# Two-layer modulated trunk with gated feed-forward, convolution and attention

A Trainium2 kernel in Tile, and a series of changes to it. Each change is traced through the code, then its result is given.

The kernel carries a latent and a context stream of 256 tokens each through two layers of modulated norms and gated feed-forward blocks, with a convolution in the first layer and attention with a sink in the second. Weight blocks arrive by DMA into `rawp` (2 slots) and are split into a high and a low F32R tile in `hip` and `lop` (4 slots each); `mm3` then adds three TensorE products into PSUM. `load` splits a whole block, while `load_half(0)` and `load_half(1)`, the tokens `L0` and `h0`, split it in two steps. The attention part runs under `tc.manual_schedule(engines=MS)`, where the token string `SEQ3` gives the order of the work on every engine. Tile adds the waits between engines and hands a slot to a new tile once the earlier tile's accesses are finished.

## The inputs

The reference program's inputs, by name, type and shape:

~~~text
x: float32 [1, 256, 1024]
c: float32 [1, 1024]
ctx: float32 [1, 256, 1024]
c_ctx: float32 [1024]
norm_g: float32 [2, 3, 1024]
ada_w: float32 [2, 1024, 9216]
ada_b: float32 [2, 9216]
ffn1_wi: float32 [2, 1024, 5632]
ffn1_wo: float32 [2, 2816, 1024]
ffn2_wi: float32 [2, 1024, 5632]
ffn2_wo: float32 [2, 2816, 1024]
conv_pw1_w: float32 [1, 1024, 2048]
conv_pw1_b: float32 [1, 2048]
conv_dw_w: float32 [1, 31, 1024]
conv_dw_b: float32 [1, 1024]
conv_ln_g: float32 [1, 1024]
conv_ln_b: float32 [1, 1024]
conv_pw2_w: float32 [1, 1024, 1024]
conv_pw2_b: float32 [1, 1024]
attn_w_qkv: float32 [1, 1024, 1536]
attn_w_o: float32 [1, 1024, 1024]
attn_sink: float32 [1, 16]
final_g: float32 [1024]
~~~

## The kernel

This version passes the check below. Parts that the changes do not touch are left out, as marked.

~~~python
from contextlib import ExitStack
from itertools import chain
import numpy as np
import concourse.bass as bass
import concourse.tile as tile
from concourse import mybir
from concourse.masks import make_identity
from concourse._compat import with_exitstack
F32 = mybir.dt.float32
F32R = mybir.dt.float32r
BF16 = mybir.dt.bfloat16
AF = mybir.ActivationFunctionType
ALU = mybir.AluOpType
P = 128
D = 1024
CT = D // P
T = 256
NFF = 22
GROUPS = ((0, 8), (8, 15), (15, 22))
CW = 31
UW = T + CW - 1
EPS = 1e-6
NEG = -1.0e30
HP = 400
LNF = (9, 3)
# ... lines 26 to 36 left out
        "T404 n6 F712 v1 v1 v1 o4 v1 n7 o6 F412 o7 v1 z3 v1 v1")
SEQ3 = ("T406 U T401 T504 V I4 T503 J4 M0 M1 K0 M2 I5 T607 J5 K1 M3 K2 M4 I6 K3 T707 J6 M5 K4 M6 I7 K5 x008 J7 r M7 "
        "K6 K7 L0 x008 x104 B a0 a1 b0 a2 b1 a3 b2 x104 h0 a4 b3 a5 b4 x108 a6 b5 a7 b6 b7 e0 x208 E0 e1 L0 x208 E1 "
        "x308 h0 x308 E3 t0 A0 e2 L0 x402 A1 X0 x404 N0 E2 h0 x406 A2 X1 x404 N1 E4 C0 L0 x506 A3 X2 x505 N2 C1 h0 "
        "x505 A4 X3 x606 N3 E5 C2 x604 D0 O0 A5 X4 x606 N4 e6 C3 L0 A6 X5 x702 N5 E6 C4 h0 x703 D1 O1 A7 X6 x702 N6 "
        "C5 L0 x703 A8 X7 x703 N7 C6 h0 x703 D2 O2 A9 X8 W00 N8 e7 C7 A10 X9 W01 N9 E7 C8 W02 D3 O3 A11 X10 W10 N10 "
        "C9 L0 W11 A12 X11 W03 N11 C10 h0 W12 D4 O4 A13 X12 W04 N12 C11 f0 W13 A14 X13 W14 N13 C12 W20 D5 O5 A15 X14 "
        "W21 N14 C13 W22 X15 W05 N15 C14 W23 W24 D6 O6 W15 C15 W25 W06 W16 D7 O7 L0 W26 W07 W17 W27 h0 Z0 Z1 Z2 Z3 "
        "Z4 y0 Z5 p0 p1 p2 p3 p4 Z6 L0 y1 p5 p6 Z7 p7 Q w7 R h0 w5")
LP1 = range(8)
LPD = range(8)
KS, KP = 20, 5
LAG = 3
SH = 16
Q = (0, 1)
QP = range(6)
SEQ = ("c1 g00 g10 c1 g20 c2 g01 g11 g21 c1 w12 x00 y00 w1 x01 y01 w5 x10 q0 x11 y10 w2 y11 d0 q1 a0 w1 r0 d1 b0 "
       "s00 r1 V00 s10 V10 h0 u00 R0 R1 u10 w8 n00 a1 o00 n01 s20 b1 o01 V20 h1 n02 u20 m10 a2 o02 m11 b2 h2 s01 "
       "Z01 c1 m12 a3 m20 b3 h3 s11 z11 c2 f4 m21 m22 s21 z21 a4 m30 b4 h4 m31 m32 a5 m40 b5 h5 m41 m42 a6 m50 b6 "
       "h6 L4 m51 m52 a7 m60 b7 h7 m61 m62 m70 m71 m72")
NQ = 34
AH = (2, 2, 2, 3)
FIN = ((0, 0), (2, 0), (4, 0), (6, 0))
NFF0 = 3
PC = (5, 6, 7)
HALF = 4
PH = 2
CH = P // PH
TQ = T // PH
J = (CW - 2 + PH) // PH + 1
UQ = TQ + J - 1
UN = {2: 16, 4: 12}[PH]
NU = PH * J // UN
MS = {getattr(mybir.EngineType, e) for e in ("SP", "PE", "Pool", "Activation", "DVE")}
LAT = slice(0, T)
CTX = slice(T, 2 * T)
SL = (LAT, CTX)
O_ADAB = 0
O_NG = O_ADAB + 144
O_PW1B = O_NG + 48
O_DWW = O_PW1B + 16
O_DWB = O_DWW + CT * CW
O_LNG = O_DWB + 8
O_LNB = O_LNG + 8
O_PW2B = O_LNB + 8
O_FG = O_PW2B + 8
O_CC = O_FG + 8
O_DWBP = O_CC + 16
N_PAR = O_DWBP + len(PC) * PH
@with_exitstack
def trunk(ctx, tc, a, out):
    nc = tc.nc
    const = ctx.enter_context(tc.tile_pool(name="const", bufs=1))
    rawp = ctx.enter_context(tc.tile_pool(name="rawp", bufs=2))
    hip = ctx.enter_context(tc.tile_pool(name="hip", bufs=4))
    lop = ctx.enter_context(tc.tile_pool(name="lop", bufs=4))
    adap = ctx.enter_context(tc.tile_pool(name="adap", bufs=3))
    work = ctx.enter_context(tc.tile_pool(name="work", bufs=2))
    small = ctx.enter_context(tc.tile_pool(name="small", bufs=2))
    hp = ctx.enter_context(tc.tile_pool(name="hp", bufs=1))
    mp = ctx.enter_context(tc.tile_pool(name="mp", bufs=1))
    ps = ctx.enter_context(tc.tile_pool(name="ps", bufs=5, space=bass.MemoryType.PSUM))
    pv = ctx.enter_context(tc.tile_pool(name="pv", bufs=1, space=bass.MemoryType.PSUM))
    pn = ctx.enter_context(tc.tile_pool(name="pn", bufs=2, space=bass.MemoryType.PSUM))
    par = const.tile([P, N_PAR], F32, name="par")
    X = const.tile([P, CT, 2 * T], F32, name="X")
    HB = hp.tile([P, CT * 2 * T + 64], F32R, name="HH")
    LB = hp.tile([P, CT * 2 * T + 64], F32R, name="HL")
    def rows(o):
        return [v[:, o:o + CT * 2 * T].rearrange("p (c t) -> p c t", c=CT) for v in (HB, LB, HB.bitcast(F32))]
    HH, HL, HHf = rows(0)
    srow = const.tile([P, 2, D], F32, name="srow")
    junk = const.tile([P, D], BF16, name="junk")
    ident = const.tile([P, P], F32, name="ident")
    onesr = const.tile([P, P], F32R, name="onesr")
    ones = onesr.bitcast(F32)
    k1024 = const.tile([P, 1], F32, name="k1024")
    epsk = const.tile([P, 1], F32, name="epsk")
    nhalf = const.tile([P, 4], F32, name="nhalf")
    scol = const.tile([P, CT, 32], F32, name="scol")
    cols = [const.tile([P, 72, 2], F32, name=f"cols{l}") for l in range(2)]
    sink = const.tile([P, 16], F32, name="sink")
    sink8 = const.tile([P, 16], F32, name="sink8")
# ... lines 120 to 126 left out
    def pcol(off, i):
        return par[:, off + i:off + i + 1]
# ... lines 129 to 131 left out
    def by_kt(t):
        return t.rearrange("p (q z n) -> p z q n", q=2, z=2)
    def fetch(n):
        while len(raws) < min(n, len(stream)):
            ap, sz, eng = stream[len(raws)]
            raw = rawp.tile([P, 2048], F32, tag="raw", name="raw")
            nc.sync.dma_start(out=raw[:, :sz], in_=ap)
            raws.append(raw)
    def load_half(q):
        i = len(got) if q == 0 else len(got) - 1
        ap, sz, eng = stream[i]
        if q == 0:
            fetch(i + 1)
            got.append((hip.tile([P, 2048], F32R, tag="hi", name="hi"), lop.tile([P, 2048], F32R, tag="lo", name="lo")))
# ... lines 146 to 154 left out
    def load(n):
        while len(got) < min(n, len(stream)):
            i = len(got)
            fetch(i + 1)
            ap, sz, eng = stream[i]
            raw = raws[i]
            raws[i] = None
            hi = hip.tile([P, 2048], F32R, tag="hi", name="hi")
            lo = lop.tile([P, 2048], F32R, tag="lo", name="lo")
            hf = hi.bitcast(F32)
            h = sz // (4 if i >= len(stream) - NQ else 2)
            m = h if eng is nc.vector else sz // 4
            for q in range(0, sz, h):
                w = h
                nc.scalar.activation(out=hi[:, q:q + w], in_=raw[:, q:q + w], func=AF.Copy)
                for z in range(q, q + w, m):
                    e = min(z + m, q + w)
                    eng.tensor_tensor(out=lo[:, z:e], in0=raw[:, z:e], in1=hf[:, z:e], op=ALU.subtract)
            got.append((hi, lo))
    used = [0]
    def block(ahead=2):
        i = used[0]
        used[0] += 1
        load(i + 1 + ahead)
        b = got[i]
        got[i] = None
        return b
    def add(aps, pool=()):
        for k, (ap, sz) in enumerate(aps):
            stream.append((ap, sz, nc.gpsimd if k in pool else nc.vector))
    def add_ffn(l, w, pool):
        aps = []
        for gi, (lo_, hi_) in enumerate(GROUPS):
            aps += [(a[f"wi{w}_{l}"][j], 2048) for j in range(lo_, hi_)]
            aps += [(a[f"wo{w}_{l}_{gi}"][cp], 2 * (hi_ - lo_) * P) for cp in range(4)]
        add(aps, pool)
    EDGE = (0, 1, 2, 30, 31, 32, 33)
    add_ffn(0, 1, tuple(range(4, 30, 2)) + EDGE[3:])
    add([(a["pw1"][i], 2048) for i in range(8)], LP1)
    add([(a["dwd"][k], UN * P) for k in range(NU * len(PC) + 2)], LPD)
    add([(a["pw2"][i], 2048) for i in range(4)], range(4))
    add_ffn(0, 2, range(34))
    add_ffn(1, 1, range(34))
    add([(a["qkv"][i], 2048) for i in range(6)], QP)
    add([(a["wo"][i], 2048) for i in range(4)], range(3))
    add_ffn(1, 2, EDGE[2:])
    def mm3(o, wh, wl, xh, xl, first, last):
        nc.tensor.matmul(o, wh, xh, start=first, stop=False)
        nc.tensor.matmul(o, wh, xl, start=False, stop=False)
        return nc.tensor.matmul(o, wl, xh, start=False, stop=last)
    def split(src, hi, lo, hif):
        i_ = nc.scalar.activation(out=hi, in_=src, func=AF.Copy)
        return i_, nc.vector.tensor_tensor(out=lo, in0=src, in1=hif, op=ALU.subtract)
    todo = [(0, t) for t in range(16, 72)] + [(1, t) for t in range(72)]
    LATONLY = set((1, t) for t in range(40, 72))
    done = [0]
    def ada(n):
        for _ in range(n):
            if done[0] >= len(todo):
                return
            l, t = todo[done[0]]
            done[0] += 1
            wt = adap.tile([P, D], F32, tag="adaw", name="adaw")
            nc.sync.dma_start(out=wt, in_=a[f"adaT{l}"][t])
            for s in range(1 if (l, t) in LATONLY else 2):
                nc.vector.tensor_tensor_reduce(
                    out=junk, in0=wt, in1=srow[:, s, :], scale=1.0, scalar=pcol(O_ADAB, 72 * l + t),
                    op0=ALU.mult, op1=ALU.add, accum_out=cols[l][:, t, s:s + 1])
    def ada_until(l, t):
        while done[0] < len(todo) and todo[done[0]] <= (l, t - 1):
            ada(1)
    accj = const.tile([P, 2 * T], F32, name="accj")
    acc = [accj[:, SL[s]] for s in range(2)]
    def accum(s, c, tail=False):
        if c == 0:
            nc.scalar.activation(out=acc[s], in_=X[:, c, SL[s]], func=AF.Square)
        else:
            sq = work.tile([P, T], F32, tag="sq", name="sq")
# ... lines 233 to 236 left out
    def bcast(cl, dst):
        dg = small.tile([P, 2, P], F32, tag="dg", name="dg")
        for b in range(2):
            nc.vector.tensor_scalar(out=dg[:, b], in0=ident, scalar1=cl[:, b:b + 1], scalar2=None, op0=ALU.mult)
        return nc.tensor.matmul(dst[:, 0:2 * P], ones, dg.rearrange("p b k -> p (b k)"), start=True, stop=True)
    powed = [None]
    def rstd_root(s, sq=None):
        parts = [acc[s]] if sq is None else [acc[s], sq]
        pc = pn.tile([P, 512], F32, tag="pn", name="pn")
        for b in range(2):
            for k, z in enumerate(parts):
                nc.tensor.matmul(pc[:, b:b + 1], z[:, b * P:(b + 1) * P], k1024, start=k == 0, stop=k == len(parts) - 1)
        return root_of(pc)
    def root_of(pc):
        v = small.tile([P, 2], F32, tag="v", name="v")
        nc.vector.tensor_scalar(out=v, in0=pc[:, 0:2], scalar1=EPS, scalar2=None, op0=ALU.add)
        r = small.tile([P, 2], F32, tag="r", name="r")
        powed[0] = nc.gpsimd.tensor_tensor(out=r, in0=v, in1=nhalf[:, 0:2], op=ALU.pow)
        return r
    def rstd(s, sq=None, r=None):
        r = rstd_root(s, sq) if r is None else r
        R = pn.tile([P, 512], F32, tag="pn", name="pn")
        bcast(r, R)
        return R
    coef = {}
    def coefs(l, i):
        if (l, i) not in coef:
            ada_until(l, 24 * i + 16)
            A = small.tile([P, CT, 2], F32, tag="A", name="A")
# ... lines 266 to 272 left out
    def norm(s, l, i, r=None):
        coefs(l, i)
        with tc.high_priority(offset=HP):
            R = rstd(s) if r is None else r
            for c in range(CT):
                modulate(s, c, l, i, R[:, :T])
    def modulate_a(s, c, l, i, R, two=0):
        t2 = work.tile([P, T], F32, tag=("t2", "sq")[two * c % 2], name="t2")
        nc.vector.scalar_tensor_tensor(out=t2, in0=X[:, c, SL[s]], scalar=coef[l, i][:, c, s:s + 1], in1=R,
                                       op0=ALU.mult, op1=ALU.mult)
        sh = cols[l][:, 24 * i + c, s:s + 1]
        normed[1] = nc.scalar.activation(out=HH[:, c, SL[s]], in_=t2, func=AF.Identity, bias=sh, scale=1.0)
        return t2, sh
    def modulate_b(s, c, t2, sh):
        return nc.vector.scalar_tensor_tensor(out=HL[:, c, SL[s]], in0=t2, scalar=sh, in1=HHf[:, c, SL[s]],
                                              op0=ALU.add, op1=ALU.subtract)
    def modulate(s, c, l, i, R):
        normed[0] = modulate_b(s, c, *modulate_a(s, c, l, i, R))
    normed = [None, None]
    def hgate(l, i):
        ada_until(l, 24 * i + 24)
        g = small.tile([P, CT, 2], F32, tag="g", name="g")
        ns = 1 if (l, i) == (1, 2) else 2
        nc.vector.tensor_scalar(out=g[:, :, :ns], in0=cols[l][:, 24 * i + 16:24 * i + 24, :ns], scalar1=0.5,
                                scalar2=None, op0=ALU.mult)
        return g
    def residual(s, c, psrc, gate):
        return nc.vector.scalar_tensor_tensor(out=X[:, c, SL[s]], in0=psrc, scalar=gate, in1=X[:, c, SL[s]],
                                              op0=ALU.mult, op1=ALU.add)
    XG = []
    def ffn(l, i, streams, pre_ctx, mid, per_block, begun=None, later=None):
        w = 1 if i == 0 else 2
        both = slice(0, 2 * T) if len(streams) == 2 else LAT
        MH = mp.tile([P, CT, 2 * T], F32R, tag="mh", name="MH")
        ML = mp.tile([P, CT, 2 * T], F32R, tag="ml", name="ML")
        MHf = MH.bitcast(F32)
        if len(streams) == 1:
            MH, ML, MHf = (v[:, :, SH:] for v in (MH, ML, MHf))
        order = [None]
        def ordered():
            k = AH[2 * l + i // 2]
            if order[0] is None:
                return block(ahead=k)
            fetch(used[0] + k + 1)
            with tc.issue_after(order[0].ins):
                return block(ahead=k)
        def paced():
            with tc.issue_after(order[0].ins):
                per_block()
        def glu(blk, kk, sl, inter):
            hi, lo = blk
            n = sl.stop - sl.start
            g = ps.tile([P, 512], F32, tag="ps", name="g")
            u = ps.tile([P, 512], F32, tag="ps", name="u")
            def one(dst, q, kt):
                o = (q * 8 + kt) * P
                mm3(dst[:, :n], hi[:, o:o + P], lo[:, o:o + P], HH[:, kt, sl], HL[:, kt, sl], kt == 0, kt == 7)
            if inter:
                for kt in range(CT):
# ... lines 332 to 339 left out
        def glu_end(g, u, kk, sl):
            n = sl.stop - sl.start
            sg = work.tile([P, 512], F32, tag="sg", name="sg")
            nc.scalar.activation(out=sg[:, :n], in_=g[:, :n], func=AF.Silu)
            mt = work.tile([P, 512], F32, tag="mt", name="mt")
            nc.vector.tensor_tensor(out=mt[:, :n], in0=sg[:, :n], in1=u[:, :n], op=ALU.mult)
            order[0] = split(mt[:, :n], MH[:, kk, sl], ML[:, kk, sl], MHf[:, kk, sl])[1]
        def outp(blk, n, cp, sl, gate, last):
            nonlocal fin
            hi, lo = blk
            w_ = sl.stop - sl.start
            for cc in range(2):
                c = 2 * cp + cc
                o_ = ps.tile([P, 512], F32, tag="ps", name="o")
                for kk in range(n):
                    o = (cc * n + kk) * P
                    mm3(o_[:, :w_], hi[:, o:o + P], lo[:, o:o + P], MH[:, kk, sl], ML[:, kk, sl], kk == 0, kk == n - 1)
                for s in streams:
                    if SL[s].start >= sl.start and SL[s].stop <= sl.stop:
                        order[0] = residual(s, c, o_[:, SL[s].start - sl.start:SL[s].stop - sl.start], gate[:, c, s:s + 1])
                        if last:
                            fin = accum(s, c, len(streams) == 1)
                            if len(streams) == 1:
                                if c % 4 == 0:
                                    XG.append(adap.tile([P, 4, T], F32, tag="adaw", name="XG"))
                                nc.scalar.activation(out=XG[c // 4][:, c % 4], in_=X[:, c, LAT], func=AF.Copy, scale=pcol(O_FG, c))
        gate = fin = None
        for gi, (j0, j1) in enumerate(GROUPS):
            j = j0
            if gi == 0 and begun:
                for k, (g, u) in enumerate(begun):
                    glu_end(g, u, k, both)
                j = j0 + len(begun)
                begun = g = u = None
            elif gi == 0:
                hb = [block(), block()]
                if len(streams) == 2:
                    for k in range(2):
                        glu(hb[k], k, LAT, k == 0)
# ... lines 379 to 394 left out
            last = gi == 2
            two = last and len(streams) == 2
            for cp in range(2 if two else 4):
                b = ordered()
# ... lines 399 to 401 left out
            if two:
# ... lines 403 to 405 left out
                if later is not None:
                    later.update(b=b, n=j1 - j0, H=MH, L=ML, g=gate)
                    return None
                mid()
# ... lines 410 to 413 left out
    R0 = work.tile([P, 2, T], F32, tag="mt", name="R0")
    sel = const.tile([P, 2], F32, name="sel")
    A0 = small.tile([P, CT, 2], F32, tag="A", name="A")
    coef[0, 0] = A0
    b1 = const.tile([P, CT], F32, name="b1")
    gu = [[pv.tile([P, 512], F32, tag="pv", name="gu") if 2 * k + q == 5 else ps.tile([P, 512], F32, tag="ps", name="gu")
           for q in range(2)] for k in range(NFF0)]
    chunks = []
    def warm(n):
        for _ in range(n):
            nc.tensor.matmul(gu[2][1][:, 0:P], ones, ident, start=True, stop=True)
    def load_chunk():
        j = len(chunks)
        if j in (0, 2, 6):
            big.append(mp.tile([P, 2, CT, 256], F32, tag=("mh", "ml", None, "mh")[j // 2], name="ch"))
        if j == 4:
            ch = [srow[:, q].rearrange("p (k n) -> p k n", n=256) for q in range(2)]
        elif j == 5:
            cr = rawp.tile([P, 2048], F32, tag="raw", name="chr")
# ... lines 433 to 438 left out
        else:
            nc.sync.dma_start(out=big[-1][:, j % 2], in_=a["ada0"][j])
        chunks.append(ch)
    asbs = {}
    def cols_a(c):
        pa = pn.tile([P, 512], F32, tag="pn", name="pa")
# ... lines 445 to 449 left out
        asb = work.tile([P, 512], F32, tag="sg", name="asb")
        nc.scalar.activation(out=asb[:, 0:256], in_=pa[:, 0:256], func=AF.Copy)
        asbs[c] = (pa, asb)
    def cols_b(c):
        pa, asb = asbs.pop(c)
        for b in range(2):
            nc.tensor.matmul(pa[:, 256 + 2 * b:258 + 2 * b], asb[:, b * P:(b + 1) * P], sel, start=True, stop=True)
        nc.vector.tensor_scalar(out=A0[:, c, :], in0=pa[:, 258:260], scalar1=b1[:, c:c + 1], scalar2=pcol(O_NG, c),
                                op0=ALU.add, op1=ALU.mult)
        nc.vector.tensor_scalar(out=cols[0][:, c, :], in0=pa[:, 256:258], scalar1=pcol(O_ADAB, c), scalar2=None, op0=ALU.add)
    def modulate2(c):
        t2 = [work.tile([P, T], F32, tag=g, name="t2") for g in ("t2", "sq")]
# ... lines 462 to 465 left out
        for s in range(2):
            nc.scalar.activation(out=HH[:, c, SL[s]], in_=t2[s], func=AF.Identity, bias=sh[s], scale=1.0)
            nc.vector.scalar_tensor_tensor(out=HL[:, c, SL[s]], in0=t2[s], scalar=sh[s], in1=HHf[:, c, SL[s]],
                                           op0=ALU.add, op1=ALU.subtract)
    def first_mm(c, k, z=(0, 3)):
        hi, lo = hb[k]
        for w, h in ((hi, HH), (hi, HL), (lo, HH))[z[0]:z[1]]:
            for q in range(2):
                o = (q * 8 + c) * P
                nc.tensor.matmul(gu[k][q], w[:, o:o + P], h[:, c, :], start=c == 0 and h is HH and w is hi,
                                 stop=c == 7 and w is lo)
    big, hb = [], []
    with tc.manual_schedule(engines=MS):
# ... lines 479 to 487 left out
        pc = pn.tile([P, 512], F32, tag="pn", name="pn")
        xx = [(hip, lop)[s].tile([P, CT, T], F32, tag=("hi", "lo")[s], name="xx") for s in range(2)]
        rs = [const.tile([P, 2], F32, name=f"r{s}") for s in range(2)]
# ... lines 491 to 506 left out
        def root(s):
            r = rs[s]
            nc.vector.tensor_reduce(out=r, in_=pc[:, 4 * s:4 * s + 4].rearrange("p (b h) -> p b h", h=2),
                                    axis=mybir.AxisListType.X, op=ALU.add)
            nc.gpsimd.tensor_tensor(out=r, in0=r, in1=nhalf[:, 0:2], op=ALU.pow)
        dgs = []
        def diag(s):
            dgs.append(small.tile([P, 2, P], F32, tag="dg", name="dg"))
            nc.vector.tensor_tensor(out=dgs[s], in0=ident[:, None, :].to_broadcast([P, 2, P]),
                                    in1=rs[s][:, :, None].to_broadcast([P, 2, P]), op=ALU.mult)
        def spread(s):
            nc.tensor.matmul(gu[2][0][:, SL[s]], ones, dgs[s].rearrange("p b k -> p (b k)"), start=True, stop=True)
        def keep(s):
            nc.scalar.activation(out=R0[:, s], in_=gu[2][0][:, SL[s]], func=AF.Copy)
        def fetch0(v):
            i, z = v // 10, v % 10
            if z == 0:
                if i == 2:
                    raws.append([adap.tile([P, 2, 512], F32, tag="adaw", name="rawz") for _ in range(2)])
                else:
                    t = rawp.tile([P, 2048], F32, tag="raw", name="raw")
                    raws.append([by_kt(t)[:, q] for q in range(2)])
            nc.sync.dma_start(out=raws[i][z], in_=by_kt(stream[i][0])[:, z])
        def split0(k, v):
            i, z = v // 10, v % 10
            if z == 0 and k == "s":
                got.append((hip.tile([P, 2048], F32R, tag="hi", name="hi"), lop.tile([P, 2048], F32R, tag="lo", name="lo")))
                hb.append(got[i])
                used[0] += 1
            hi, lo = (by_kt(t)[:, z] for t in hb[i])
# ... lines 537 to 560 left out
    Dt = mp.tile([P, CT, 2 * T], F32, tag="mh", name="Dt")
    U = mp.tile([P, CT, max(2 * UW, 2 * PH * UQ)], F32, tag="ml", name="U")
    UV = U[:, :, :2 * UW].rearrange("p c (s w) -> p c s w", s=2)
    UP = U[:, :, :2 * PH * UQ].rearrange("p c (h s w) -> p c h s w", h=PH, s=2)
# ... lines 565 to 567 left out
    SK = adap.tile([P, 2, 2 * T], F32, tag="adaw", name="SK")
    S1, K0 = SK[:, 0], SK[:, 1]
    def pw1_mm(cs, kts, sl, first=True):
        for kt in kts:
            for blk, u, g in cs:
                hi, lo = blk
                for q, dst in enumerate((u, g)):
                    o = (q * 8 + kt) * P
                    mm3(dst[:, :sl.stop - sl.start], hi[:, o:o + P], lo[:, o:o + P], HH[:, kt, sl], HL[:, kt, sl], kt == 0, kt == 7)
    def pw1_end(u, g, c, sl):
        n = sl.stop - sl.start
        sg = work.tile([P, 512], F32, tag="sg", name="sg")
# ... lines 580 to 596 left out
    def wk(c, k):
        return pcol(O_DWW, c * CW + k)
    def dview(c, a_, b_):
        return Dt[:, c, a_ * T:b_ * T].rearrange("p (s t) -> p s t", t=T)
    lag = []
    def stats(c, a_, b_):
# ... lines 603 to 609 left out
        sq = work.tile([P, 512], F32, tag="sg", name="sqj")
        nc.scalar.activation(out=sq[:, q], in_=d, func=AF.Square)
        lag.append([LAG, lambda: nc.vector.tensor_tensor(out=accj[:, q], in0=accj[:, q], in1=sq[:, q], op=ALU.add)])
    def step(n=1):
        for z in lag:
            z[0] -= n
        while lag and lag[0][0] <= 0:
            lag.pop(0)[1]()
    ended = set()
    def taps_v(c, a_, b_, ks=0):
        At = pv.tile([P, 512], F32, tag="pv", name="A").rearrange("p (s t) -> p s t", t=T)
        def src(k, z=slice(a_, b_)):
            return UV[:, c, z, k:k + T]
# ... lines 623 to 643 left out
    def taps_p(c, a_, b_):
        def some(a_, b_, k0, k1):
            n = b_ - a_
            A_ = dview(c, a_, b_)
            if k0 == 1:
                nc.scalar.activation(out=A_, in_=UV[:, c, a_:b_, 0:T], func=AF.Identity, scale=wk(c, 0), bias=pcol(O_DWB, c))
            for k in range(k0, k1, 2):
                pr = adap.tile([P, 2, 2, T], F32, tag="adaw", name="pr")
# ... lines 652 to 663 left out
        def __init__(self):
            self.gens = []
# ... lines 666 to 675 left out
    UHL = []
    def upart(z, c):
        if c == HALF:
            return z[:, len(PC) * 2 * PH * UQ:][:, :UW]
        i = PC.index(c) * 2 * PH * UQ
        return z[:, i:i + 2 * PH * UQ].rearrange("p (h s w) -> p h s w", h=PH, s=2)
    def split_u(c):
        if not UHL:
            UHL.append(hip.tile([P, 2048], F32R, tag="hi", name="UH"))
            UHL.append(lop.tile([P, 2048], F32R, tag="lo", name="UL"))
        split(UV[:, HALF, 1] if c == HALF else UP[:, c], upart(UHL[0], c), upart(UHL[1], c), upart(UHL[0].bitcast(F32), c))
    def taps_t(c):
        o_ = ps.tile([P, 512], F32, tag="ps", name="o")
# ... lines 689 to 722 left out
    def ln_stat(s):
        pc = pn.tile([P, 512], F32, tag="pn", name="pn")
        for z, o in ((S1[:, SL[s]], 0), (acc[s], 2)):
            for b in range(2):
                nc.tensor.matmul(pc[:, o + b:o + b + 1], z[:, b * P:(b + 1) * P], k1024, start=True, stop=True)
        return pc
    def ln_root(pc):
        m = small.tile([P, 2], F32, tag="mr", name="m")
        nc.vector.tensor_copy(out=m, in_=pc[:, 0:2])
        v = small.tile([P, 2], F32, tag="v", name="v")
        nc.vector.tensor_tensor(out=v, in0=m, in1=m, op=ALU.mult)
        nc.vector.scalar_tensor_tensor(out=v, in0=pc[:, 2:4], scalar=EPS, in1=v, op0=ALU.add, op1=ALU.subtract)
        r = small.tile([P, 2], F32, tag="r", name="r")
        nc.gpsimd.tensor_tensor(out=r, in0=v, in1=nhalf[:, 0:2], op=ALU.pow)
        return m, r
    def ln_scale(s, c, R):
        t2 = work.tile([P, T], F32, tag="t2", name="t2")
        nc.vector.tensor_tensor(out=t2, in0=Dt[:, c, SL[s]], in1=R[:, T:], op=ALU.subtract)
        nc.vector.tensor_tensor(out=t2, in0=t2, in1=R[:, :T], op=ALU.mult)
        y = work.tile([P, T], F32, tag="sq", name="sq")
        nc.scalar.activation(out=y, in_=t2, func=AF.Silu, scale=pcol(O_LNG, c), bias=pcol(O_LNB, c))
        nc.scalar.activation(out=HH[:, c, SL[s]], in_=y, func=AF.Copy)
        return y
    def ln_low(s, c, y):
        nc.vector.tensor_tensor(out=HL[:, c, SL[s]], in0=y, in1=HHf[:, c, SL[s]], op=ALU.subtract)
    def ln(s):
        with tc.high_priority(offset=HP):
            m, r = ln_root(ln_stat(s))
            R = pn.tile([P, 512], F32, tag="pn", name="pn")
# ... lines 752 to 755 left out
    def proj(blk, cp, s, gate, bias):
        hi, lo = blk
        for cc in range(2):
            c = 2 * cp + cc
            o_ = ps.tile([P, 512], F32, tag="ps", name="o")
            for kt in range(CT):
                o = (cc * 8 + kt) * P
                mm3(o_[:, :T], hi[:, o:o + P], lo[:, o:o + P], HH[:, kt, SL[s]], HL[:, kt, SL[s]], kt == 0, kt == 7)
            if bias is None:
                residual(s, c, o_[:, :T], gate[:, c, s:s + 1])
            else:
                y = work.tile([P, 512], F32, tag="mt", name="y")[:, :T]
# ... lines 768 to 774 left out
    def new_ug():
        return [ps.tile([P, 512], F32, tag="ps", name="ug") for _ in range(2)]
    def take():
        i = used[0]
        used[0] += 1
        b = got[i]
        got[i] = None
        return b
    load(used[0] + 2)
    with tc.manual_schedule(engines=MS):
        st = {}
        both = slice(0, 2 * T)
        def put(k, *v):
            st[k] = v[0] if len(v) == 1 else v
        def begin(c, sl):
            st["g", c] = [take() if sl != CTX else st.pop(("w", c)), *new_ug()]
            if sl == LAT:
                st["w", c] = st["g", c][0]
        def lat(k):
            if k == 0:
                for c in range(2):
                    begin(c, LAT)
            pw1_mm([st["g", c] for c in range(2)], (k,), LAT)
        def ctx_(c):
            begin(c, CTX)
            pw1_mm([st["g", c]], range(8), CTX)
        def full(c):
            begin(c, both)
            pw1_mm([st["g", c]], range(8), both)
        def end(c, sl):
            _, u, g = st.pop(("g", c))
            pw1_end(u, g, c, sl)
        def spot():
            R = st["R"] = pn.tile([P, 512], F32, tag="pn", name="pn")
            bcast(st.pop("r"), R)
        def ready(f, z):
            dummy = small.tile([P, 1], F32, tag="es", name="pre")
            nc.scalar.activation(out=dummy, in_=z, func=f)
        def shift():
            while 0 not in ended:
                qv.pump(1)
            pk = pn.tile([P, 512], F32, tag="pn", name="pn")
            nc.tensor.matmul(pk, ones, Dt[:, 0, :], start=True, stop=True)
            nc.scalar.activation(out=K0, in_=pk, func=AF.Copy, scale=1.0 / P)
        def first_stats():
            nc.vector.tensor_tensor(out=Dt[:, 0, :], in0=Dt[:, 0, :], in1=K0, op=ALU.subtract)
            stats(0, 0, 2)
        def tap(c, n):
            gen = st.setdefault(("t", c), taps_t(c))
            for _ in range(n):
                next(gen, None)
        def closed():
            qv.pump(99)
            step(9)
        def root():
            st["m"], st["r"] = ln_root(st.pop("pc"))
            st["R"] = pn.tile([P, 512], F32, tag="pn", name="pn")
        ops = {
# ... lines 833 to 836 left out
            "C": ctx_, "P": full, "S": split_u, "v": qv.pump, "R": qp.pump, "L": lambda _: load_half(0), "h": lambda _: load_half(1),
            "d": lambda v: ready(AF.Silu, ones[:, 0:1]) if v else ready(AF.Sigmoid, HHf[:, CT - 1, 0:1]), "K": lambda _: shift(), "D": lambda _: first_stats(),
            "T": lambda v: tap(v // 100, v % 100), "G": lambda c: spread(c), "H": lambda v: spread(v // 10, v % 10),
            "F": lambda v: centre(v // 100, v // 10 % 10, v % 10), "Q": lambda c: stats(c, 0, 2), "z": step,
# ... lines 841 to 856 left out
        proj(pb[cp], cp, 1, g2, O_PW2B)
    pb = None
    left = {}
    ffn(0, 2, (0, 1), pre_ctx=lambda: norm(1, 0, 2), mid=lambda: norm(0, 1, 0),
        per_block=lambda: ada(1 + (done[0] < 56)))
    ffn(1, 0, (0, 1), pre_ctx=lambda: norm(1, 1, 0), mid=None, per_block=lambda: ada(2), later=left)
    HH, HL, HHf = rows(SH)
    rest = {}
    def left_mm(c):
        o_ = rest[c] = ps.tile([P, 512], F32, tag="ps", name="o")
        (hi, lo), n = left["b"][c // 2 - 2], left["n"]
        for kk in range(n):
            o = (c % 2 * n + kk) * P
            mm3(o_[:, :T], hi[:, o:o + P], lo[:, o:o + P], left["H"][:, kk, CTX], left["L"][:, kk, CTX], kk == 0, kk == n - 1)
            yield
    def left_square(c):
        residual(1, c, rest.pop(c)[:, :T], left["g"][:, c, 1:2])
        rest["sq", c] = work.tile([P, T], F32, tag="sq", name="sq")
        nc.scalar.activation(out=rest["sq", c], in_=X[:, c, CTX], func=AF.Square)
    def left_sum(c):
        zs = [rest.pop(("sq", c))]
        if c == 4:
            rest["pc"] = pn.tile([P, 512], F32, tag="pn", name="pn")
# ... lines 880 to 884 left out
    cs = work.tile([P, 512], F32, tag="sg", name="cs")
# ... lines 886 to 892 left out
    def two(z):
        return z.rearrange("p (q t) -> p q t", q=2)
    def qkv_bank(k):
        QH, QL = qk
# ... lines 897 to 903 left out
    def keep_room():
        left.clear()
        qk.extend(mp.tile([P, 3072], F32R, tag=g, name="Q" + g[1].upper()) for g in ("mh", "ml"))
    def qkv_mm(k):
# ... lines 908 to 914 left out
        bank = banks[k] = (ps if k < 3 else pn).tile([P, 512], F32, tag="ps" if k < 3 else "pn", name="o")
        sl = SL[1] if k in (3, 5) else SL[0]
        for q, kt in [(q, kt) for kt in range(CT) for q in range(2)] if k == 0 else [(q, kt) for q in range(2) for kt in range(CT)]:
                d = bank[:, q * T:(q + 1) * T]
                if k == 0:
                    o = (q * 8 + kt) * P
                    mm3(d, hi[:, o:o + P], lo[:, o:o + P], HH[:, kt, sl], HL[:, kt, sl], kt + q == 0, kt + q == CT)
                elif k in (4, 5):
                    tk = slice(sl.start + q * P, sl.start + (q + 1) * P)
                    o = kt * T
                    mm3(d, HH[:, kt, tk], HL[:, kt, tk], hi[:, o:o + T], lo[:, o:o + T], kt == 0, kt == 7)
                else:
                    o = (q * 8 + kt) * P
                    mm3(d, hi[:, o:o + P], lo[:, o:o + P], HH[:, kt, sl], HL[:, kt, sl], kt == 0, kt == 7)
                yield
    banks, gens = {}, {}
    def pump(v):
        k, n = v // 100, v % 100
        if k not in gens:
            gens[k] = qkv_mm(k)
        for _ in range(n):
            next(gens[k])
    def turn(k):
        b = banks[k]
        nc.vector.stream_shuffle(out=turned, in_=b, mask=[j ^ 16 for j in range(32)])
        nc.gpsimd.tensor_tensor(out=two(turned), in0=two(turned), in1=sin2, op=ALU.mult)
        nc.vector.tensor_tensor(out=two(b), in0=two(b), in1=cos2, op=ALU.mult)
    def keep_qkv(k):
# ... lines 943 to 950 left out
        else:
            split(two(b), *qkv_bank(k))
    homes = []
    for _ in range(3):
        z = adap.tile([P, 2, 520], F32, tag="adaw", name="S")
        homes.append([z[:, h, :513] for h in range(2)])
    homes.append([work.tile([P, 528], F32, tag="mt", name="S")[:, :513] for _ in range(2)])
    soft, PT, acc_wo = {}, {}, {}
    def scores(i):
        t, qb = i // 2, i % 2
        j = t // 4
        sc = [ps.tile([P, 512], F32, tag="ps", name="sc") for _ in range(2)]
        q0, k0 = t * T + qb * P, 2048 + 512 * j
        QH, QL = qk
        for n, (q_, k_) in enumerate(((QH, QH), (QH, QL), (QL, QH))):
            for h in range(2):
                rows = slice(64 * h, 64 * h + 64)
                nc.tensor.matmul(sc[h], q_[rows, q0:q0 + P], k_[rows, k0:k0 + 512], start=n == 0, stop=n == 2)
        mx = small.tile([P, 2], F32, tag="mx", name="mx")
        for h in range(2):
            nc.vector.tensor_tensor_reduce(
                out=homes[i % 4][h][:, :512], in0=sc[h], in1=msk[:, qb, :], scale=1.0, scalar=sink8[:, 2 * t + h:2 * t + h + 1],
                op0=ALU.add, op1=ALU.max, accum_out=mx[:, h:h + 1])
            nc.gpsimd.tensor_copy(out=homes[i % 4][h][:, 512:513], in_=sink8[:, 2 * t + h:2 * t + h + 1])
        nb = small.tile([P, 2], F32, tag="nb", name="nb")
        nc.vector.tensor_scalar(out=nb, in0=mx, scalar1=-0.125, scalar2=None, op0=ALU.mult)
        soft[i] = nb
    def exps(i):
        nb = soft.pop(i)
        den = small.tile([P, 2], F32, tag="den", name="den")
        for h in range(2):
            z = homes[i % 4][h]
            nc.scalar.activation(out=z, in_=z, func=AF.Exp, scale=0.125, bias=nb[:, h:h + 1], accum_out=den[:, h:h + 1])
        nc.vector.reciprocal(out=den, in_=den)
        soft[i] = den
    def shares(i):
        den = soft.pop(i)
        for h in range(2):
            z = homes[i % 4][h][:, :512]
            nc.gpsimd.tensor_scalar(out=z, in0=z, scalar1=den[:, h:h + 1], scalar2=0.0, op0=ALU.mult, op1=ALU.add)
    def shares_t(i):
        t, qb = i // 2, i % 2
        if t % 2 not in PT:
            PT[t % 2] = (hip, lop)[t % 2].tile([P, 4, 512], F32, tag=("hi", "lo")[t % 2], name="PT")
        for h in range(2):
            pt = ps.tile([P, 512], F32, tag="ps", name="pt")
            for kb in range(4):
                nc.tensor.transpose(out=pt[:, kb * P:(kb + 1) * P], in_=homes[i % 4][h][:, kb * P:(kb + 1) * P], identity=ident)
            q0 = h * T + qb * P
            o, pt = PT[t % 2][:, :, q0:q0 + P], pt.rearrange("p (k q) -> p k q", k=4)
# ... lines 1001 to 1004 left out
    ov = pv.tile([P, 2, T], F32, tag="pv", name="ov")
# ... lines 1006 to 1012 left out
    def keep_values(t):
        split(ov[:, t % 2], HH[:, t, CTX], HL[:, t, CTX], HHf[:, t, CTX])
    def out_last(cc):
        if cc == 0:
            acc_wo[3] = take(), ps.tile([P, 512], F32, tag="ps", name="o")
        (hi, lo), o_ = acc_wo[3]
        for t in range(CT):
            o = (cc * 8 + t) * P
            mm3(o_[:, cc * T:(cc + 1) * T], hi[:, o:o + P], lo[:, o:o + P], HH[:, t, CTX], HL[:, t, CTX], t == 0, t == 7)
    def out_mm(cp, t):
        if t == 0:
            acc_wo[cp] = (take(), (pn if cp < 2 else ps).tile([P, 512], F32, tag="pn" if cp < 2 else "ps", name="o"))
        (hi, lo), o_ = acc_wo[cp]
        for cc in range(2):
            o = (cc * 8 + t) * P
            mm3(o_[:, cc * T:(cc + 1) * T], hi[:, o:o + P], lo[:, o:o + P], HH[:, t, CTX], HL[:, t, CTX], t == 0 and cc == 0, t == 7 and cc == 1)
    sqs = []
    def out_end(c):
        o_ = acc_wo[c // 2][1] if c % 2 == 0 else acc_wo.pop(c // 2)[1]
        residual(0, c, o_[:, c % 2 * T:(c % 2 + 1) * T], g2[:, c, 0:1])
        if c < 4:
            if c == 2:
                st["sg"] = work.tile([P, 512], F32, tag="sg", name="sq")
            z = (turned if c < 2 else st["sg"])[:, c % 2 * T:(c % 2 + 1) * T]
        else:
            z = work.tile([P, T], F32, tag=("t2", "sq")[c % 2], name="sq")
        nc.scalar.activation(out=z, in_=X[:, c, LAT], func=AF.Square)
        sqs[c:c] = [z]
    def out_sum(c):
        if c == 0:
            sqs.append(pn.tile([P, 512], F32, tag="pn", name="pn"))
        for b in range(2):
            nc.tensor.matmul(sqs[-1][:, b:b + 1], sqs[c][:, b * P:(b + 1) * P], k1024, start=c + b == 0, stop=c + b == CT)
    def out_spread():
        st["R"] = pn.tile([P, 512], F32, tag="pn", name="pn")
        bcast(st["root"], st["R"])
    def busy(n):
        for _ in range(n):
            nc.tensor.matmul(ov[:, 0, 0:P], ones, ident, start=True, stop=True)
    def take():
        i = used[0]
        used[0] += 1
        b = got[i]
        got[i] = None
        return b
    with tc.manual_schedule(engines=MS):
        st = {}
        def spot():
            st["R"] = pn.tile([P, 512], F32, tag="pn", name="pn")
            bcast(st.pop("r"), st["R"])
        def mod_a(c):
            st["a", c] = modulate_a(1, c, 1, 1, st["R"][:, :T], 1)
            if c == CT - 1:
                st.pop("R")
        def exp_table():
            dummy = small.tile([P, 1], F32, tag="g", name="pre")
            nc.scalar.activation(out=dummy, in_=ones[:, 0:1], func=AF.Exp)
        def lat_spread():
            st["RL"] = pn.tile([P, 512], F32, tag="pn", name="pn")
            bcast(st.pop("rl"), st["RL"])
        def mod_lat(c):
            st["l", c] = modulate_a(0, c, 1, 1, st["RL"][:, :T])
            if c == CT - 1:
                st.pop("RL")
        def left_pump(v):
            c, n = v // 100, v % 100
            gen = rest.setdefault(("mm", c), left_mm(c))
            for _ in range(n):
                next(gen)
        ops = {"x": pump, "r": lambda _: st.update(r=root_of(rest.pop("pc"))), "B": lambda _: spot(), "a": mod_a,
# ... lines 1083 to 1087 left out
               "Q": lambda _: st.update(root=root_of(sqs[-1])), "R": lambda _: out_spread(), "w": busy,
               "f": lambda _: fetch(len(got) + 2), "L": lambda _: load_half(0), "h": lambda _: load_half(1)}
        for t in SEQ3.split():
            ops[t[0]](int(t[1:] or 0))
        root = st["R"]
        sqs.clear()
        z = st = ov = homes = msk = cos2 = sin2 = cs = None
    norm(0, 1, 2, root)
    with tc.issue_after(normed[0].ins), tc.issue_after(normed[1].ins):
        load(used[0] + 3)
    sq = ffn(1, 2, (0,), pre_ctx=None, mid=None, per_block=lambda: ada(1))
    R = rstd(0, sq)
# ... lines 1100 to 1104 left out
def _cols(v):
    return np.asarray(v).reshape(-1, P).T
def _lhs(w, tiles):
    k = w.shape[0] // P
    w = w.reshape(k, P, -1, P)[:, :, tiles]
    return w.transpose(1, 2, 0, 3).reshape(P, -1)
def _rope_consts():
# ... lines 1112 to 1117 left out
    C = np.zeros((64, T), np.float32)
    S = np.zeros((64, T), np.float32)
# ... lines 1120 to 1125 left out
def _consts():
    i = np.arange(P)[:, None, None] + P * np.arange(2)[None, :, None]
    j = np.arange(512)[None, None, :]
    m = np.where((j < T) & (np.abs(i - j) > 128), np.float32(NEG), np.float32(0)).astype(np.float32)
    C, S = _rope_consts()
    return np.concatenate([m.reshape(P, 1024), C, S], axis=1).astype(np.float32)
def _arrays(i):
# ... lines 1133 to 1139 left out
    bp = np.tile(i["conv_dw_b"][0].reshape(CT, PH, CH)[list(PC)].reshape(-1, 1, CH), (1, PH, 1)).reshape(-1, P).T
# ... lines 1141 to 1145 left out
    for l in range(2):
        a[f"adaT{l}"] = i["ada_w"][l].T.reshape(72, P, D)
        for w in (1, 2):
            wi = i[f"ffn{w}_wi"][l].reshape(CT, P, 2, NFF, P)
            a[f"wi{w}_{l}"] = wi.transpose(3, 1, 2, 0, 4).reshape(NFF, P, 2048)
            wo = i[f"ffn{w}_wo"][l]
            for g, (j0, j1) in enumerate(GROUPS):
                a[f"wo{w}_{l}_{g}"] = np.stack([_lhs(wo[j0 * P:j1 * P], [2 * q, 2 * q + 1]) for q in range(4)])
    a["pw1"] = np.stack([_lhs(i["conv_pw1_w"][0], [c, 8 + c]) for c in range(8)])
    dwd = np.zeros((len(PC), PH, J, PH, CH, PH, CH), np.float32)
    w = i["conv_dw_w"][0].reshape(CW, CT, PH, CH)[:, list(PC)]
    ch = np.arange(CH)
    for j in range(J):
        for q in range(PH):
            for p in range(PH):
                k = PH * j + q - p
                if 0 <= k < CW:
                    dwd[:, :, j, q, ch, p, ch] = w[k]
    dwd = dwd.reshape(len(PC), NU, UN, P, P).transpose(0, 1, 3, 2, 4)
    diag = np.zeros((2, P, 16, P), np.float32)
    for k in range(CW):
# ... lines 1167 to 1175 left out
    a["qkv"] = np.stack(blocks)
    wo = i["attn_w_o"][0].reshape(16, 64, D)[heads].reshape(D, D)
    a["wo"] = np.stack([_lhs(wo, [2 * q, 2 * q + 1]) for q in range(4)])
    a["sink"] = i["attn_sink"][0][heads].reshape(1, 16)
    a["cst"] = _consts()
    return {k: np.ascontiguousarray(v) for k, v in a.items()}
def _build(nc, arrays):
    aps = {k: nc.dram_tensor(f"in_{k}", v.shape, mybir.dt.from_np(v.dtype), kind="ExternalInput").ap()
           for k, v in arrays.items()}
    out = nc.dram_tensor("out_0", (P, CT, T), F32, kind="ExternalOutput").ap()
    with tile.TileContext(nc, schedule_with_timeline_sim=True) as tc:
        trunk(tc, aps, out)
# ... lines 1188 to 1197 left out
~~~

## The check

Each version is built for the chip and then run in the instruction-level simulator with its race detector on. The run must end, and the outputs must be finite and agree with the reference within bounds. A version can fail by a data race (a PSUM bank conflict among them), a semaphore race, a deadlock, NaN or inf, wrong values, a read of memory that it has not written, or a refusal by the build. The simulator fills memory that was never written with NaN and refuses most reads of bytes that still belong to an earlier tile. Tile gives a tile its slot at its first write; tiles of one tag take their slots in the order in which the code first writes them, while other ready work may be reordered; a deadlock over slots is found when the kernel is built.

## Change 1, to the kernel above

~~~diff
--- before.py
+++ after.py
@@ -47,7 +47,6 @@
 LPD = range(8)
 KS, KP = 20, 5
 LAG = 3
-SH = 16
 Q = (0, 1)
 QP = range(6)
 SEQ = ("c1 g00 g10 c1 g20 c2 g01 g11 g21 c1 w12 x00 y00 w1 x01 y01 w5 x10 q0 x11 y10 w2 y11 d0 q1 a0 w1 r0 d1 b0 "
@@ -100,11 +99,9 @@
     pn = ctx.enter_context(tc.tile_pool(name="pn", bufs=2, space=bass.MemoryType.PSUM))
     par = const.tile([P, N_PAR], F32, name="par")
     X = const.tile([P, CT, 2 * T], F32, name="X")
-    HB = hp.tile([P, CT * 2 * T + 64], F32R, name="HH")
-    LB = hp.tile([P, CT * 2 * T + 64], F32R, name="HL")
-    def rows(o):
-        return [v[:, o:o + CT * 2 * T].rearrange("p (c t) -> p c t", c=CT) for v in (HB, LB, HB.bitcast(F32))]
-    HH, HL, HHf = rows(0)
+    HH = hp.tile([P, CT, 2 * T], F32R, name="HH")
+    HL = hp.tile([P, CT, 2 * T], F32R, name="HL")
+    HHf = HH.bitcast(F32)
     srow = const.tile([P, 2, D], F32, name="srow")
     junk = const.tile([P, D], BF16, name="junk")
     ident = const.tile([P, P], F32, name="ident")
@@ -306,8 +303,6 @@
         MH = mp.tile([P, CT, 2 * T], F32R, tag="mh", name="MH")
         ML = mp.tile([P, CT, 2 * T], F32R, tag="ml", name="ML")
         MHf = MH.bitcast(F32)
-        if len(streams) == 1:
-            MH, ML, MHf = (v[:, :, SH:] for v in (MH, ML, MHf))
         order = [None]
         def ordered():
             k = AH[2 * l + i // 2]
@@ -860,7 +855,6 @@
     ffn(0, 2, (0, 1), pre_ctx=lambda: norm(1, 0, 2), mid=lambda: norm(0, 1, 0),
         per_block=lambda: ada(1 + (done[0] < 56)))
     ffn(1, 0, (0, 1), pre_ctx=lambda: norm(1, 1, 0), mid=None, per_block=lambda: ada(2), later=left)
-    HH, HL, HHf = rows(SH)
     rest = {}
     def left_mm(c):
         o_ = rest[c] = ps.tile([P, 512], F32, tag="ps", name="o")
~~~

The change removes `SH` and `rows`, makes `HH`, `HL` and `HHf` plain tiles used at one fixed position throughout, and drops the column offset of `MH` and `ML` in the single-stream `ffn`. Two things are to be checked: whether every later write to `HH` and `HL` is ordered after the last read of the bytes it replaces, and whether no remaining code needs `rows`, `HB`, `LB` or `SH`.

`hp` has `bufs=1`, and `HH` and `HL` are allocated once, so no slot changes hands; Tile orders accesses by its record of reads and writes. `rows(SH)` had shifted every row by 16 columns across row borders; now `HH[:, c, SL[s]]` names the same bytes everywhere. The context columns are reused inside `SEQ3`. `qkv_mm` reads them for `k in (3, 5)` in sixteen steps each, and `x308 x308` and `x506`, `x505`, `x505` run those steps ahead of `O0`, where `keep_values` overwrites row 0. The write is later in the code, so it waits for those matmuls. In the single-stream `ffn`, `glu_end` writes and `outp` reads the same `MH[:, kk, sl]`, with `LAT` being columns 0 to 255 of 512.

`SH` stood in `v[:, :, SH:]` and `rows(SH)`, and `HB` and `LB`, apart from their definitions, only inside `rows`; all those lines go. `scores` uses the name `rows` but binds it first, with `rows = slice(64 * h, 64 * h + 64)`. `HH.bitcast(F32)` keeps the shape, since both types are four bytes wide. Nothing printed needs a removed name.

Verdict: it passes the check.

Result: the version passed the check.

## Change 2, on top of change 1

~~~diff
--- before.py
+++ after.py
@@ -42,7 +42,7 @@
         "C5 L0 x703 A8 X7 x703 N7 C6 h0 x703 D2 O2 A9 X8 W00 N8 e7 C7 A10 X9 W01 N9 E7 C8 W02 D3 O3 A11 X10 W10 N10 "
         "C9 L0 W11 A12 X11 W03 N11 C10 h0 W12 D4 O4 A13 X12 W04 N12 C11 f0 W13 A14 X13 W14 N13 C12 W20 D5 O5 A15 X14 "
         "W21 N14 C13 W22 X15 W05 N15 C14 W23 W24 D6 O6 W15 C15 W25 W06 W16 D7 O7 L0 W26 W07 W17 W27 h0 Z0 Z1 Z2 Z3 "
-        "Z4 y0 Z5 p0 p1 p2 p3 p4 Z6 L0 y1 p5 p6 Z7 p7 Q w7 R h0 w5")
+        "Z4 y0 Z5 p0 p1 p2 p3 p4 Z6 L0 y1 p5 p6 Z7 p7 Q h0 w7 R w5")
 LP1 = range(8)
 LPD = range(8)
 KS, KP = 20, 5
@@ -948,7 +948,7 @@
     for _ in range(3):
         z = adap.tile([P, 2, 520], F32, tag="adaw", name="S")
         homes.append([z[:, h, :513] for h in range(2)])
-    homes.append([work.tile([P, 528], F32, tag="mt", name="S")[:, :513] for _ in range(2)])
+    homes.append([work.tile([P, 536], F32, tag="mt", name="S")[:, :513] for _ in range(2)])
     soft, PT, acc_wo = {}, {}, {}
     def scores(i):
         t, qb = i // 2, i % 2
~~~

The change moves the last `h0` of `SEQ3` ahead of `w7` and `R`, and widens the two `S` tiles of tag `mt` from 528 to 536 columns. Two things are to be checked: whether the larger `mt` slots of `work` still fit in SBUF beside the other pools, and whether `load_half(1)` at its new place completes the pair opened by the preceding `L0` without blocking `out_spread`.

Tag `mt` of `work` has `bufs=2`, and a slot takes the size of its largest tile. That grows from 528 × 4 = 2112 to 536 × 4 = 2144 bytes, so the two slots add 64 bytes per partition. The printed kernel held 64 extra columns in both `HB` and `LB`, 512 bytes per partition, which the version it starts from has given up. The total stays 448 bytes below a layout that fits.

`load_half(1)` works on index `len(got) - 1`. From the last `L0` to the moved `h0` stand `y1 p5 p6 Z7 p7 Q`; `out_last` takes a block only for `cc == 0`, and none of these appends to `got`. The pair is therefore the one that `L0` opened, its slots are already held, and its raw block was requested by `f0`.

The half's copy and subtraction need only that raw block and that pair. They need neither the `ov` matmuls of `w7` nor the `pn` tile of `out_spread`. `pn` has two slots: the `wo` banks that they held were last read by `Z1` and `Z3`, so one now holds the sums in `sqs` and the other is free. `R` proceeds.

Verdict: it passes the check.

Result: the version passed the check.

## Change 3, on top of change 2

~~~diff
--- before.py
+++ after.py
@@ -40,9 +40,9 @@
         "x308 h0 x308 E3 t0 A0 e2 L0 x402 A1 X0 x404 N0 E2 h0 x406 A2 X1 x404 N1 E4 C0 L0 x506 A3 X2 x505 N2 C1 h0 "
         "x505 A4 X3 x606 N3 E5 C2 x604 D0 O0 A5 X4 x606 N4 e6 C3 L0 A6 X5 x702 N5 E6 C4 h0 x703 D1 O1 A7 X6 x702 N6 "
         "C5 L0 x703 A8 X7 x703 N7 C6 h0 x703 D2 O2 A9 X8 W00 N8 e7 C7 A10 X9 W01 N9 E7 C8 W02 D3 O3 A11 X10 W10 N10 "
-        "C9 L0 W11 A12 X11 W03 N11 C10 h0 W12 D4 O4 A13 X12 W04 N12 C11 f0 W13 A14 X13 W14 N13 C12 W20 D5 O5 A15 X14 "
-        "W21 N14 C13 W22 X15 W05 N15 C14 W23 W24 D6 O6 W15 C15 W25 W06 W16 D7 O7 L0 W26 W07 W17 W27 h0 Z0 Z1 Z2 Z3 "
-        "Z4 y0 Z5 p0 p1 p2 p3 p4 Z6 L0 y1 p5 p6 Z7 p7 Q h0 w7 R w5")
+        "C9 L0 W11 A12 X11 W03 N11 C10 h0 W12 D4 O4 A13 X12 W04 N12 C11 L0 W13 A14 X13 W14 N13 C12 W20 D5 O5 A15 X14 "
+        "W21 N14 C13 h0 W22 X15 W05 N15 C14 W23 W24 D6 O6 W15 C15 W25 W06 W16 W26 D7 O7 W07 W17 W27 Z0 Z1 Z2 Z3 L0 "
+        "Z4 Z5 y0 p0 p1 p2 p3 Z6 h0 y1 p4 p5 p6 Z7 p7 Q w7 R w5")
 LP1 = range(8)
 LPD = range(8)
 KS, KP = 20, 5
~~~

The change replaces `f0` in `SEQ3` with an `L0`, places the remaining `L0` and `h0` entries earlier, and reorders `W26`, `Z5`, `y0` and `p4`. Two things are to be checked: whether the `hi` and `lo` slots wanted by the `L0` after `C11` are released without work queued behind it, and whether each reordered output step still follows the steps that produce its operands.

`hip` has `bufs=4`. `ffn(1, 0, ...)` leaves two of six `qkv` blocks loaded and the first four `L0` load the rest. The `L0` after `C3`, `C5` and `C9` load `wo` blocks 0 to 2, and the one after `C11` wants block 3. By then the even `PT` tile and those three blocks hold all four `hi` slots. `PT[0]` is read until `D6`, the blocks until `W07`, `W17` and `W27`.

The new tile's first write is Activation's copy. Engine order is that of `SEQ3`, and the Trainium skill's page "PSUM — Partial Sum Buffer" calls the ScalarE queue strict FIFO, so `X13` stands behind the copy. `D6` needs the shares of `exps(13)`, hence `X13`. `W07`, `W17` and `W27` need `HH[:, 7, CTX]` from `O7`, hence `X14` and `X15`. Each release waits for an exponential behind the copy, and the copy waits for a release.

The moved output steps are in order: `W26` follows `O6`, `Z5` follows `W27`, `y0` follows the block's `h0`, and `p4` follows `Z4`. The schedule stops earlier, at the `hi` slot.

Verdict: it deadlocks.

Result: the version deadlocked.

~~~text
DeadlockException: Deadlock detected!
Tile hi_11564 (needed by I-11566, InstActivation from kernel.py::145) is waiting for a slot of tag 'hi' (without tag= or offset=, a tile's tag is its name) of pool 'hip' (bufs=4); all of that tag's slots are held by PT_10887, hi_11122, hi_11233, hi_11454.
Tile raw_11853 (needed by I-11854, InstDMACopy from kernel.py::135) is waiting for a slot of tag 'raw' (without tag= or offset=, a tile's tag is its name) of pool 'rawp' (bufs=2); all of that tag's slots are held by raw_11507, raw_11671.
Tile adaw_12245 (needed by I-12246, InstDMACopy from kernel.py::215) is waiting for a slot of tag 'adaw' (without tag= or offset=, a tile's tag is its name) of pool 'adap' (bufs=3); all of that tag's slots are held by S_10325, S_10326, adaw_12174.
[cut]
~~~

## Change 4, on top of change 2

~~~diff
--- before.py
+++ after.py
@@ -41,8 +41,8 @@
         "x505 A4 X3 x606 N3 E5 C2 x604 D0 O0 A5 X4 x606 N4 e6 C3 L0 A6 X5 x702 N5 E6 C4 h0 x703 D1 O1 A7 X6 x702 N6 "
         "C5 L0 x703 A8 X7 x703 N7 C6 h0 x703 D2 O2 A9 X8 W00 N8 e7 C7 A10 X9 W01 N9 E7 C8 W02 D3 O3 A11 X10 W10 N10 "
         "C9 L0 W11 A12 X11 W03 N11 C10 h0 W12 D4 O4 A13 X12 W04 N12 C11 f0 W13 A14 X13 W14 N13 C12 W20 D5 O5 A15 X14 "
-        "W21 N14 C13 W22 X15 W05 N15 C14 W23 W24 D6 O6 W15 C15 W25 W06 W16 D7 O7 L0 W26 W07 W17 W27 h0 Z0 Z1 Z2 Z3 "
-        "Z4 y0 Z5 p0 p1 p2 p3 p4 Z6 L0 y1 p5 p6 Z7 p7 Q h0 w7 R w5")
+        "W21 N14 C13 W22 X15 W05 N15 C14 W23 W24 D6 O6 W15 C15 W25 W06 W16 W26 D7 O7 L0 h0 W07 W17 W27 Z0 Z1 Z2 Z3 "
+        "L0 Z4 Z5 y0 p0 p1 p2 p3 Z6 h0 y1 p4 p5 p6 Z7 p7 Q w7 R w5")
 LP1 = range(8)
 LPD = range(8)
 KS, KP = 20, 5
~~~

The change keeps `f0`, puts `h0` directly after the `L0` behind `O7`, moves the next `L0` and `h0` earlier, and reorders `W26`, `Z5`, `y0` and `p4` in `SEQ3`. Two things are to be checked: whether each moved `L0` gets `hi` and `lo` slots whose release needs nothing queued behind it, and whether each reordered output step follows the steps that produce its operands.

`hip` and `lop` have four slots each. At the `L0` behind `O7`, which loads `wo` block 3, blocks 0 to 2 hold three in each pool, and the even and odd `PT` tiles hold the fourth `hi` and `lo`. Their last readers are `D6` and `D7`, both ahead of this `L0`, as are `C14`, `C15` and the exponentials that feed them. The `h0` directly behind fills the same pair and asks for no slot.

At the next `L0`, after `Z3`, blocks 0 to 3 fill the slots. Block 0 is last read by `W07`, which needs `O7`; both stand ahead, and `Z1` has popped the block from `acc_wo`. The release that each moved `L0` needs does not need later work.

`W26` reads row 6, written by `O6` earlier. `Z5` reads the bank that `W27` closed. `y0` takes block 3, completed by its `h0`, and `Z6` reads the result before `y1` starts its group in that bank. `p4` reads the square of `Z4` after `Z6` has written another `t2` tile, but `work` has two slots per tag. `Z0` to `Z5` precede `p0`, so `sqs[c:c]` keeps the sum tile last.

Verdict: it passes the check.

Result: the version passed the check.

## Change 5, on top of change 2

~~~diff
--- before.py
+++ after.py
@@ -40,9 +40,9 @@
         "x308 h0 x308 E3 t0 A0 e2 L0 x402 A1 X0 x404 N0 E2 h0 x406 A2 X1 x404 N1 E4 C0 L0 x506 A3 X2 x505 N2 C1 h0 "
         "x505 A4 X3 x606 N3 E5 C2 x604 D0 O0 A5 X4 x606 N4 e6 C3 L0 A6 X5 x702 N5 E6 C4 h0 x703 D1 O1 A7 X6 x702 N6 "
         "C5 L0 x703 A8 X7 x703 N7 C6 h0 x703 D2 O2 A9 X8 W00 N8 e7 C7 A10 X9 W01 N9 E7 C8 W02 D3 O3 A11 X10 W10 N10 "
-        "C9 L0 W11 A12 X11 W03 N11 C10 h0 W12 D4 O4 A13 X12 W04 N12 C11 f0 W13 A14 X13 W14 N13 C12 W20 D5 O5 A15 X14 "
-        "W21 N14 C13 W22 X15 W05 N15 C14 W23 W24 D6 O6 W15 C15 W25 W06 W16 D7 O7 L0 W26 W07 W17 W27 h0 Z0 Z1 Z2 Z3 "
-        "Z4 y0 Z5 p0 p1 p2 p3 p4 Z6 L0 y1 p5 p6 Z7 p7 Q h0 w7 R w5")
+        "C9 L0 W11 A12 X11 W03 N11 C10 h0 W12 D4 O4 A13 X12 W04 N12 C11 L0 W13 A14 X13 W14 N13 C12 W20 D5 O5 A15 X14 "
+        "W21 N14 C13 h0 W22 X15 W05 N15 C14 W23 W24 D6 O6 W15 C15 W25 W06 W16 W26 D7 O7 W07 W17 W27 Z0 Z1 Z2 Z3 L0 "
+        "Z4 Z5 y0 p0 p1 p2 p3 Z6 h0 y1 p4 p5 p6 Z7 p7 Q w7 R w5")
 LP1 = range(8)
 LPD = range(8)
 KS, KP = 20, 5
@@ -193,7 +193,7 @@
     add_ffn(0, 2, range(34))
     add_ffn(1, 1, range(34))
     add([(a["qkv"][i], 2048) for i in range(6)], QP)
-    add([(a["wo"][i], 2048) for i in range(4)], range(3))
+    add([(a["wo"][i], 2048) for i in range(4)], range(4))
     add_ffn(1, 2, EDGE[2:])
     def mm3(o, wh, wl, xh, xl, first, last):
         nc.tensor.matmul(o, wh, xh, start=first, stop=False)
~~~

The change replaces `f0` in `SEQ3` with an `L0`, moves later loads and output steps, and assigns the fourth `wo` block's subtraction to `nc.gpsimd` instead of `nc.vector`. Two things are to be checked: whether that block's `lo` writes, in Pool's order, wait on nothing queued behind them, and whether the `hi` slot for the `L0` after `C11` is released without later Activation work.

`range(4)` puts index 3 of the `wo` group into `pool`, so its subtraction runs on `nc.gpsimd`. It reads the block's `hi` tile and writes a `lo` tile. In `SEQ3` Pool's `shares(13)`, token `N13`, comes behind it, and so do `N14` and `N15`. `lop` has four slots, held by the odd `PT` tile and `wo` blocks 0 to 2. They are released by `D7`, `W07`, `W17` and `W27`, which need `N14` and `N15`. So the `lo` write does wait on Pool work behind it, a second fault. The `hi` tile that it reads comes first.

`hip` also has four slots: the even `PT` tile and blocks 0 to 2 hold them after `C11`. The new `hi` tile is first written by Activation's copy, and `X13` is queued behind that copy in ScalarE's strict FIFO, as the Trainium skill's page "PSUM — Partial Sum Buffer" describes it. `PT[0]` is free only after `D6`, which needs `exps(13)`. The blocks are free only after `W07`, `W17` and `W27`, which need `O7` and so `X14` and `X15`. The copy waits for a slot, and all four slots wait for exponentials behind the copy.

Verdict: it deadlocks.

Result: the version deadlocked.

~~~text
DeadlockException: Deadlock detected!
Tile hi_11564 (needed by I-11566, InstActivation from kernel.py::145) is waiting for a slot of tag 'hi' (without tag= or offset=, a tile's tag is its name) of pool 'hip' (bufs=4); all of that tag's slots are held by PT_10887, hi_11122, hi_11233, hi_11454.
Tile raw_11855 (needed by I-11856, InstDMACopy from kernel.py::135) is waiting for a slot of tag 'raw' (without tag= or offset=, a tile's tag is its name) of pool 'rawp' (bufs=2); all of that tag's slots are held by raw_11507, raw_11673.
Tile adaw_12247 (needed by I-12248, InstDMACopy from kernel.py::215) is waiting for a slot of tag 'adaw' (without tag= or offset=, a tile's tag is its name) of pool 'adap' (bufs=3); all of that tag's slots are held by S_10325, S_10326, adaw_12176.
[cut]
~~~
